# A change to a kernel

A Trainium2 kernel in Tile. Each change is traced through the code before it is run; then its result is given, and at the end why.

## The inputs

From the reference program:

~~~python
D_MODEL = 1024
BATCH = 1
SEQ = 2048
DEPTH = 1
LRU_HEADS = 16
LRU_HEAD_DIM = 64
D_LRU = LRU_HEADS * LRU_HEAD_DIM
SC_GROUPS = 8
SC_GROUP_DIM = 64
D_SC = SC_GROUPS * SC_GROUP_DIM
D_MIX = D_LRU + D_SC
D_IN = 2 * D_LRU + 3 * D_SC
LRU_CONV_WIDTH = 4
SC_CONV_WIDTH = 3
RG_C = 8.0
D_FF = 3 * D_MODEL
FFN_CONV_WIDTH = 3
EPS = 1e-6
kernel_name = "hymba_style_rglru_shortconv_convffn"
_drawn_inputs = setup_inputs
def setup_inputs(seed: int = 0) -> dict:
    key = jax.random.key(seed)
    ks = jax.random.split(key, 20)
    f32 = jnp.float32
    res_scale = (2.0 * DEPTH) ** -0.5
    x = jax.random.normal(ks[0], (BATCH, SEQ, D_MODEL), f32)
    norm1_g = 1.0 + 0.02 * jax.random.normal(ks[1], (DEPTH, D_MODEL), f32)
    w_in = jax.random.normal(ks[2], (DEPTH, D_MODEL, D_IN), f32) * D_MODEL ** -0.5
    lru_conv_w = jax.random.normal(ks[3], (DEPTH, LRU_CONV_WIDTH, D_LRU), f32) * LRU_CONV_WIDTH ** -0.5
    lru_conv_b = 0.02 * jax.random.normal(ks[4], (DEPTH, D_LRU), f32)
    lru_wa = jax.random.normal(ks[5], (DEPTH, LRU_HEADS, LRU_HEAD_DIM, LRU_HEAD_DIM), f32) * LRU_HEAD_DIM ** -0.5
    lru_ba = 0.02 * jax.random.normal(ks[6], (DEPTH, D_LRU), f32)
    lru_wx = jax.random.normal(ks[7], (DEPTH, LRU_HEADS, LRU_HEAD_DIM, LRU_HEAD_DIM), f32) * LRU_HEAD_DIM ** -0.5
    lru_bx = 0.02 * jax.random.normal(ks[8], (DEPTH, D_LRU), f32)
    u = jax.random.uniform(ks[9], (DEPTH, D_LRU), f32, minval=0.9, maxval=0.999)
    a0 = u ** (1.0 / RG_C)
    lru_lambda = jnp.log(a0) - jnp.log1p(-a0)
    sc_conv_w = jax.random.normal(ks[10], (DEPTH, SC_CONV_WIDTH, D_SC), f32) * SC_CONV_WIDTH ** -0.5
    w_out = jax.random.normal(ks[11], (DEPTH, D_MIX, D_MODEL), f32) * D_MIX ** -0.5 * res_scale
    norm2_g = 1.0 + 0.02 * jax.random.normal(ks[12], (DEPTH, D_MODEL), f32)
    w_up = jax.random.normal(ks[13], (DEPTH, D_MODEL, 2 * D_FF), f32) * D_MODEL ** -0.5
    ffn_conv_w = jax.random.normal(ks[14], (DEPTH, FFN_CONV_WIDTH, 2 * D_FF), f32) * FFN_CONV_WIDTH ** -0.5
    w_down = jax.random.normal(ks[15], (DEPTH, D_FF, D_MODEL), f32) * D_FF ** -0.5 * res_scale
    final_g = 1.0 + 0.02 * jax.random.normal(ks[16], (D_MODEL,), f32)
    return {"x": x, "norm1_g": norm1_g, "w_in": w_in, "lru_conv_w": lru_conv_w,
            "lru_conv_b": lru_conv_b, "lru_wa": lru_wa, "lru_ba": lru_ba, "lru_wx": lru_wx,
            "lru_bx": lru_bx, "lru_lambda": lru_lambda, "sc_conv_w": sc_conv_w, "w_out": w_out,
            "norm2_g": norm2_g, "w_up": w_up, "ffn_conv_w": ffn_conv_w, "w_down": w_down,
            "final_g": final_g}
def setup_inputs(seed=0):
    import zlib
    import numpy as np
    out = dict(_drawn_inputs(seed))
    spreads = {}
    factors = {'norm1_g': 3.493,
     'lru_ba': 55.859,
     'lru_bx': 57.883,
     'norm2_g': 17.363,
     'final_g': 8.176,
     'lru_conv_b': 5.713}
    for name, (base, spread) in spreads.items():
        noise = np.random.default_rng([zlib.crc32(name.encode()), seed]).standard_normal(out[name].shape)
        drawn = base * np.exp(spread * noise) if base else spread * noise
        out[name] = __import__('jax').numpy.asarray(drawn.astype(out[name].dtype))
    for name, factor in factors.items():
        out[name] = (out[name] * factor).astype(out[name].dtype)
    return out
~~~

## The kernel

This version passes the check below. Parts that the changes do not touch are left out, as marked.

~~~python
from contextlib import ExitStack
import concourse.bass as bass
import concourse.tile as tile
from concourse import mybir
from concourse._compat import with_exitstack
F32 = mybir.dt.float32
F32R = mybir.dt.float32r
AF = mybir.ActivationFunctionType
ALU = mybir.AluOpType
P = 128
D = 1024
S = 2048
KC = D // P
T = 1024
NB = 512
NH = S // T
NLRU = 8
NSC = 4
NFF = 24
UNITS = [(u[0], int(u[1])) for u in "L0 L1 S0 L2 L3 S1 L4 L5 S2 L6 L7 S3".split()]
EPS = 1e-6
HP = 120
HW = 90
WARM = 11
NOUT = NLRU + NSC
NI = NFF // 2
W_OPS = ["W21", "W11", "W22", "W12"]
S_OPS = ["S1", "S2", "S3", "S4"]
F_OPS = ["B11", "B21", "B22", "T1", "T2", "T3", "T4"]
SWEEPS = [
    ("W11", "B11", True),
    ("S1", "T1", False),
    ("S2", "T2", True),
    ("W12", "B21", False),
    ("S3", "T3", True),
    ("S4", "B22", False),
    ("W22", "T4", True),
]
TAKEN = [
# ... lines 40 to 47 left out
PLACE = {"11": (0, 0), "12": (0, 1), "21": (1, 0), "22": (1, 1)}
O_G1, O_G2, O_GF = 0, 8, 16
O_LCW = 24
O_LCB = O_LCW + 32
O_BA = O_LCB + 8
O_BX = O_BA + 8
O_LAM = O_BX + 8
O_SCW = O_LAM + 8
O_FCW = O_SCW + 12
NPAR = O_FCW + 144
# ... lines 58 to 69 left out
):
    nc = tc.nc
    ctx.enter_context(tc.manual_schedule(engines={mybir.EngineType.PE, mybir.EngineType.SP}))
    cp = ctx.enter_context(tc.tile_pool(name="cp", bufs=1))
    sb = ctx.enter_context(tc.tile_pool(name="sb", bufs=1))
    ub = ctx.enter_context(tc.tile_pool(name="ub", bufs=1))
    dr = ctx.enter_context(tc.tile_pool(name="dr", bufs=1, space=bass.MemoryType.DRAM))
    pp = ctx.enter_context(tc.tile_pool(name="pp", bufs=8, space=bass.MemoryType.PSUM))
    prm = cp.tile([P, NPAR], F32, name="prm")
    nc.sync.dma_start(prm, par)
    ones = cp.tile([P, P], F32, name="ones")
    nc.gpsimd.memset(ones, 1.0 / D)
    ones_r = cp.tile([P, P], F32R, name="ones_r")
    nc.scalar.activation(ones_r, ones, AF.Copy)
    eps = cp.tile([P, 1], F32, name="eps")
    nc.gpsimd.memset(eps, EPS)
    c8 = cp.tile([P, NLRU], F32, name="c8")
    nc8 = cp.tile([P, NLRU], F32, name="nc8")
    xl_halo = cp.tile([P, NLRU, 3], F32, name="xl_halo")
    h_last = cp.tile([P, NLRU], F32, name="h_last")
    p_halo = cp.tile([P, NSC, 2], F32, name="p_halo")
    u_halo = cp.tile([P, 2 * NFF, 2], F32, name="u_halo")
    y_d = [[dr.tile([P, T], F32, name=f"y_d{h}_{k}") for k in range(NOUT)] for h in range(NH)]
    f_d = [{o: [dr.tile([P, 2, NB], F32, name=f"f_d{h}_{o}_{k}") for k in range(NI // 2)] for o in F_OPS} for h in range(NH)]
    s_d = {o: [dr.tile([P, 2, NB], F32, name=f"s_d{o}_{k}") for k in range(NI // 2)] for o in S_OPS}
    x2_d = [[dr.tile([2, P, T], F32, name=f"x2_d{h}_{m}") for m in range(KC // 2)] for h in range(NH)]
    x3_d = [dr.tile([2, P, T], F32, name=f"x3_d{m}") for m in range(KC // 2)]
    def col(o):
        return prm[:, o : o + 1]
    def page(name, tag, bufs):
        return sb.tile([P, 2, NB], F32, name=name, tag=tag, bufs=bufs)
    def act(name):
        return page(name, "act", 28)
    def wpage(name):
        return page(name, "w", 10)
    def tmp(name):
        return page(name, "tmp", 7)
    def big(name, side):
        return ub.tile([P, T + 3], F32, name=name, tag="ab"[side], bufs=2)
    def raw_tile(name):
        return sb.tile([P, 6, NB], F32, name=name, tag="wr", bufs=2)
    def pst(name):
        return pp.tile([P, NB], F32, name=name, tag="ps")
    def pst2(name):
        return [pst(f"{name}_b{b}") for b in range(T // NB)]
    def flat(t):
        return t.rearrange("p a b -> p (a b)")
    def r32(ap):
        return ap.bitcast(F32R)
    def blk(b):
        return slice(b * NB, (b + 1) * NB)
    def decay_rates():
        z = cp.tile([P, NLRU], F32, name="dz")
        t = cp.tile([P, NLRU], F32, name="dt")
        e = cp.tile([P, NLRU], F32, name="de")
        s2 = cp.tile([P, NLRU], F32, name="ds2")
# ... lines 126 to 133 left out
        for _ in range(3):
# ... lines 135 to 146 left out
        nc.vector.tensor_scalar(nc8, t, -8.0, None, ALU.mult)
    waiting = []
    def defer(n, dst, src):
        waiting.append([n, dst, src])
    def tick():
        for w in waiting:
            w[0] -= 1
        while waiting and waiting[0][0] <= 0:
            _, dst, src = waiting.pop(0)
            nc.sync.dma_start(dst, src)
    def split(hi, lo, src):
        nc.scalar.activation(r32(hi), src, AF.Copy)
        nc.vector.tensor_tensor(r32(lo), src, hi, ALU.subtract)
    def mm3(ps, w, x, first, last):
        (whi, wlo), (xhi, xlo) = w, x
        for i, (a, b) in enumerate(((whi, xhi), (whi, xlo), (wlo, xhi))):
            nc.tensor.matmul(ps, r32(a), r32(b), start=(first and i == 0), stop=(last and i == 2))
    gate_raw = {}
    def load_parts(src, name, parts, gate=None):
        tile_ = raw_tile(f"wr_{name}")
        raw = flat(tile_)
        hi = flat(wpage(f"wh_{name}"))
        lo = flat(wpage(f"wl_{name}"))
        n = T // parts
        for i in range(parts):
            ks = slice(i * n, (i + 1) * n)
            nc.sync.dma_start(raw[:, ks], src[:, ks])
            with tc.high_priority(offset=HW):
                split(hi[:, ks], lo[:, ks], raw[:, ks])
            if gate is not None and i == 0:
                gate_raw[gate] = tile_[:, 4, : 2 * P]
                nc.sync.dma_start(gate_raw[gate], w_gate[gate])
            yield hi, lo
    def load_weights(src, name, gate=None):
        out = next(load_parts(src, name, 1, gate))
        tick()
        return out
    def wcol(hl, k):
        s = slice(k * P, (k + 1) * P)
        return hl[0][:, s], hl[1][:, s]
    def product_step(ps, w, x, first, last):
        (whi, wlo), (xhi, xlo) = w, x
        for i, (a, b) in enumerate(((whi, xhi), (whi, xlo), (wlo, xhi))):
            for t in range(T // NB):
                nc.tensor.matmul(
                    ps[t], r32(a), r32(b[:, blk(t)]), start=(first and i == 0), stop=(last and i == 2)
                )
    def product(ps, wts, acts):
        n = len(acts)
        for k in range(n):
            product_step(ps, wcol(wts, k), acts[k], k == 0, k == n - 1)
    def add_square(acc, src, first, name, eng):
        if first:
            nc.scalar.activation(acc, src, AF.Square)
        else:
            sq = flat(tmp(f"sq_{name}"))[:, : src.shape[-1]]
            nc.scalar.activation(sq, src, AF.Square)
            eng.tensor_tensor(acc, acc, sq, ALU.add)
    def mean_split(acc, name):
        n = acc.shape[-1]
        hi = flat(tmp(f"rh_{name}"))[:, :n]
        lo = flat(tmp(f"rl_{name}"))[:, :n]
        with tc.high_priority(offset=HP):
            split(hi, lo, acc)
        return hi, lo
    def inv_rms(acc, name, parts=None):
        n = acc.shape[-1]
        terms = parts or mean_split(acc, name)
        pss = [pst(f"ms_{name}_{t}") for t in range(0, n, NB)]
        for i, x in enumerate(terms):
            for b, p in enumerate(pss):
                nc.tensor.matmul(p, ones_r, r32(x[:, blk(b)]), start=i == 0, stop=i == len(terms) - 1)
        with tc.high_priority(offset=HP):
            y = flat(tmp(f"ry_{name}"))[:, :n]
            for b, p in enumerate(pss):
                nc.scalar.activation(y[:, blk(b)], p, AF.Abs_reciprocal_sqrt, bias=eps)
                nc.vector.scalar_tensor_tensor(acc[:, blk(b)], p, EPS, y[:, blk(b)], ALU.add, ALU.mult)
            nc.vector.scalar_tensor_tensor(acc, acc, -0.5, y, ALU.mult, ALU.mult)
            nc.vector.scalar_tensor_tensor(acc, acc, 1.5, y, ALU.add, ALU.mult)
        return acc
    def with_halo(name, n, half, store, side):
        t = big(name, side)
        if half == 0:
            nc.gpsimd.memset(t[:, 0:n], 0.0)
        else:
            nc.gpsimd.tensor_copy(t[:, 0:n], store)
        return t
    def keep_halo(t, n, half, store):
        if half < NH - 1:
            nc.gpsimd.tensor_copy(store, t[:, T : T + n])
    def conv(dst, src, taps, o_w, bias=None):
        last = taps - 1
        if bias is None:
# ... lines 240 to 244 left out
    def lru_conv(c, half, ps, rs):
        xl = with_halo(f"xl{half}_{c}", 3, half, xl_halo[:, c, :], c % 2)
        evac(xl[:, 3 : 3 + T], ps, rs)
        keep_halo(xl, 3, half, xl_halo[:, c, :])
        cv = flat(act(f"cv{half}_{c}"))
        conv(cv, xl, 4, O_LCW + 4 * c, bias=col(O_LCB + c))
        xc = (flat(act(f"xch{half}_{c}")), flat(act(f"xcl{half}_{c}")))
        split(xc[0], xc[1], cv)
        return xc, cv
    def lru_gate(c, half, ps, rs):
        g = flat(act(f"g{half}_{c}"))
        evac(g, ps, rs)
        return g
    def gate_weights(c, half):
        raw = gate_raw[c]
        gw = flat(act(f"gw{half}_{c}"))
        hi, lo = gw[:, 0 : 2 * P], gw[:, 2 * P : 4 * P]
        with tc.high_priority(offset=HW):
            split(hi, lo, raw)
        return hi, lo
    def lru_gates(c, half, xc, gw):
        pss = []
        for g, name in enumerate("ri"):
            ps = pst2(f"z{name}{half}_{c}")
            product_step(ps, wcol(gw, g), xc, True, True)
            pss.append(ps)
        return pss
# ... lines 272 to 274 left out
        with tc.high_priority(offset=HP):
# ... lines 276 to 294 left out
    def in_product(o, half, acts):
        ps = pst2(f"zin{half}_{o}")
        product(ps, load_weights(w_in[o], f"in{half}_{o}", o - NLRU if NLRU <= o < 2 * NLRU else None), acts)
        return ps
    def evac(dst, ps, rs):
        with tc.high_priority(offset=HP):
            for b, p in enumerate(ps):
                nc.vector.tensor_tensor(dst[:, blk(b)], p, rs[:, blk(b)], ALU.mult)
# ... lines 303 to 319 left out
    def x_prep(half, k, parts=1):
        x = (flat(act(f"x{half}_{k}")) if half == 0 else big(f"x{half}_{k}", k % 2))[:, :T]
        hi = flat(act(f"xh{half}_{k}"))
        lo = flat(act(f"xl{half}_{k}"))
        g = col(O_G1 + k)
        n = T // parts
        for i in range(parts):
            ts = slice(i * n, (i + 1) * n)
            nc.sync.dma_start(x[:, ts], xT[k, :, half * T + i * n : half * T + (i + 1) * n])
            nc.scalar.activation(r32(hi[:, ts]), x[:, ts], AF.Copy, scale=g)
            nc.vector.scalar_tensor_tensor(r32(lo[:, ts]), x[:, ts], g, hi[:, ts], ALU.mult, ALU.subtract)
        return hi, lo, x
    def x_square(half, k, acc, x):
        add_square(acc, x, k == 0, f"a{half}_{k}", nc.vector)
    def first_product(unit):
        kind, c = unit
        return c if kind == "L" else 20 + c
    def in_phase(half, acts, acc, between):
        if half == 0:
            acts = []
            loads = [load_parts(w_in[o], f"in{half}_{o}", KC // 2, g) for o, g in ((0, None), (NLRU, 0))]
            wts = [None, None]
            pss = [pst2(f"zin{half}_{o}") for o in (0, NLRU)]
            xs = []
            for k in range(KC):
                for i, ld in enumerate(loads):
                    wts[i] = next(ld, wts[i])
                hi, lo, x = x_prep(half, k, 2 if k == 0 else 1)
                acts.append((hi, lo))
                xs.append(x)
                for ps, wt in zip(pss, wts):
                    product_step(ps, wcol(wt, k), acts[k], k == 0, k == KC - 1)
            for k in range(KC):
                x_square(half, k, acc, xs[k])
        else:
            pss = [in_product(o, half, acts) for o in (0, NLRU)]
        parts = mean_split(acc, f"a{half}")
        gw = gate_weights(0, half)
        ps_2 = in_product(1, half, acts) if half == 0 else None
        rs = inv_rms(acc, f"a{half}", parts)
        xc, cv = lru_conv(0, half, pss[0], rs)
        if half == 0:
            decay_rates()
        cur = (xc, cv, lru_gate(0, half, pss[1], rs))
        ps_n = None
        for n, (kind, c) in enumerate(UNITS):
            nxt = UNITS[n + 1] if n + 1 < len(UNITS) else None
            if kind == "L":
                if len(cur) < 3:
                    cur = (*cur, lru_gate(c, half, in_product(NLRU + c, half, acts), rs))
                xc, cv, g = cur
                ps_n = ps_2 or in_product(first_product(nxt), half, acts)
                ps_2 = None
                ps_g = in_product(NLRU + nxt[1], half, acts) if n == 0 else None
                if n > 0:
                    gw = gate_weights(c, half)
                gates = lru_gates(c, half, xc, gw)
                if nxt[0] == "L":
                    cur = lru_conv(nxt[1], half, ps_n, rs)
                    if ps_g is not None:
                        cur = (*cur, lru_gate(nxt[1], half, ps_g, rs))
                y = lru_scan(c, half, cv, g, *gates)
            else:
                pr = sc_first(c, half, acts, rs, ps_n)
                y = sc_second(c, half, acts, rs, pr)
                if nxt is not None:
                    ps_n = in_product(first_product(nxt), half, acts)
                    cur = lru_conv(nxt[1], half, ps_n, rs)
            defer(4, y_d[half][n], y)
            between(n)
    def load_k2(src, spilled, t, k, name, ypage):
        raw = raw_tile(f"wr_{name}_{k}")
        w = raw[:, 0:4, :].rearrange("p (k a) c -> p k (a c)", k=2)
        nc.sync.dma_start(w, src[k : k + 2].rearrange("k p m -> p k m"))
        for i in range(2):
            nc.sync.dma_start(raw[:, 4 + i, :], spilled[k + i][:, blk(t)])
        tick()
        out = []
        for i in range(2):
            hi = flat(wpage(f"wh_{name}_{k + i}"))
            lo = flat(wpage(f"wl_{name}_{k + i}"))
            yb = ypage(f"yb_{name}_{k + i}")
            with tc.high_priority(offset=HW):
                split(yb[:, 0, :], yb[:, 1, :], raw[:, 4 + i, :])
                split(hi, lo, w[:, i, :])
            out.append(((hi, lo), yb))
        return out
    def project(half, nk, src, spilled, name, residual, done, beside, late=None, last_k=0):
        step = 0
        for t in range(T // NB):
            pss = [pst(f"{name}{half}_{t}_{i}") for i in range(KC)]
            fin = last_k if t == T // NB - 1 else 0
            held = []
            res = None
            def steps(k, wt, yb, ms):
                for m in ms:
                    mm3(pss[m], wcol(wt, m), (yb[:, 0, :], yb[:, 1, :]), k == 0, k == nk - 1)
            wts = None
            for k in range(nk):
                if k % 2 == 0:
                    wts = load_k2(src, spilled, t, k, f"{name}{half}_{t}", act if last_k else wpage)
                wt, yb = wts[k % 2]
                if k == nk - 4:
                    res = [residual(t, i) for i in range(KC // 2)]
                if t > 0 and late is not None and k < 3:
                    if k == 2:
                        late()
                    steps(k, wt, yb, range(KC - 1))
                    held.append((k, wt, yb))
                    if k == 2:
                        for h in held:
                            steps(*h, (KC - 1,))
                        held = []
                elif k >= nk - fin:
                    held.append((k, wt, yb))
                else:
                    steps(k, wt, yb, range(KC))
                beside(step)
                step += 1
            for i in range(KC // 2):
                for m in (2 * i, 2 * i + 1) if held else ():
                    for h in held:
                        steps(*h, (m,))
                    with tc.high_priority(offset=HP):
                        nc.vector.tensor_tensor(res[i][:, m % 2, :], pss[m], res[i][:, m % 2, :], ALU.add)
                    done(t, i, res[i], m % 2)
                if not held:
                    with tc.high_priority(offset=HP):
                        for m in range(2):
                            nc.vector.tensor_tensor(res[i][:, m, :], pss[2 * i + m], res[i][:, m, :], ALU.add)
                    done(t, i, res[i], None)
    def add_squares(acc, t, i, r, name):
        a = acc[:, blk(t)]
        sq = tmp(f"sq_{name}_{t}_{i}")
        nc.scalar.activation(flat(sq), flat(r), AF.Square)
        if i == 0:
            nc.vector.tensor_tensor(a, sq[:, 0, :], sq[:, 1, :], ALU.add)
        else:
            nc.vector.tensor_tensor(a, a, sq[:, 0, :], ALU.add)
            nc.vector.tensor_tensor(a, a, sq[:, 1, :], ALU.add)
    def res_page(name, side):
        return ub.tile([P, 2, NB], F32, name=name, tag="ab"[side], bufs=2)
    def x_residual(half):
        def get(t, i):
            r = res_page(f"xr{half}_{t}_{i}", i % 2)
            o = half * T + t * NB
            nc.sync.dma_start(r, xT[2 * i : 2 * i + 2, :, o : o + NB].rearrange("m p c -> p m c"))
            return r
        return get
    def x2_residual(half, alloc):
        def get(t, i):
            r = alloc(f"x2r{half}_{t}_{i}")
            nc.sync.dma_start(r, x2_d[half][i][:, :, blk(t)].rearrange("m p c -> p m c"))
            return r
        return get
    def store_pair(dst, t, r, when=1):
        defer(when, dst[:, :, blk(t)].rearrange("m p c -> p m c"), r)
    def h_prep(half, k, rs):
        a = big(f"ha{half}_{k}", 0)[:, :T]
        b = big(f"hb{half}_{k}", 0)[:, :T]
        for t, kk in ((a, k), (b, k + 4)):
            nc.sync.dma_start(t, x2_d[half][kk // 2][kk % 2])
            nc.vector.scalar_tensor_tensor(t, t, col(O_G2 + kk), rs, ALU.mult, ALU.mult)
        c = flat(tmp(f"hc{half}_{k}"))
        q = flat(tmp(f"hq{half}_{k}"))[:, :NB]
        t0, t1 = blk(0), blk(1)
        nc.vector.tensor_tensor(c[:, t0], a[:, t0], a[:, t1], ALU.subtract)
        nc.vector.scalar_tensor_tensor(c[:, t1], c[:, t0], -1.0, b[:, t1], ALU.mult, ALU.subtract)
        nc.vector.tensor_tensor(a[:, t1], b[:, t1], a[:, t1], ALU.subtract)
        nc.vector.scalar_tensor_tensor(q, c[:, t1], -1.0, b[:, t0], ALU.mult, ALU.subtract)
        out = {}
        for t, names in ((a, ("B11", "T3")), (b, ("B21", "B22")), (c, ("T1", "T2"))):
            hi, lo = act(f"hh{names[0]}{half}_{k}"), act(f"hl{names[0]}{half}_{k}")
            split(flat(hi), flat(lo), t)
            for i, n in enumerate(names):
                out[n] = (hi[:, i, :], lo[:, i, :])
        t4 = act(f"ht{half}_{k}")
        split(t4[:, 0, :], t4[:, 1, :], q)
        out["T4"] = (t4[:, 0, :], t4[:, 1, :])
        return out
    def up_weights(half, j):
        n = f"up{half}_{j}"
        raw = raw_tile(f"wr_{n}")
        for dst, ch in ((raw[:, 1:4:2, :], j), (raw[:, 0:3:2, :], NFF + j)):
            nc.sync.dma_start(dst, w_up[ch].rearrange("p (h c) -> p h c", h=2))
        tick()
        def two(lo_i, hi_i, name):
            src = raw[:, lo_i : hi_i + 1 : hi_i - lo_i, :]
            hi, lo = wpage(f"wh{name}_{n}"), wpage(f"wl{name}_{n}")
            split(hi, lo, src)
            return [(hi[:, i, :], lo[:, i, :]) for i in range(2)]
        def add(o, a, b):
            nc.vector.tensor_tensor(raw[:, o, :], raw[:, a, :], raw[:, b, :], ALU.add)
        add(4, 2, 0)
        w11, s1 = two(1, 4, "a")
        add(5, 4, 1)
        w12, s2 = two(3, 5, "b")
        add(1, 1, 0)
        s3, w22 = two(1, 2, "c")
        add(0, 5, 3)
        d = wpage(f"whd_{n}")
        split(d[:, 0, :], d[:, 1, :], raw[:, 0, :])
        return {"W11": w11, "W12": w12, "W22": w22, "S1": s1, "S2": s2, "S3": s3, "S4": (d[:, 0, :], d[:, 1, :])}
    class Pair:
        def __init__(self, half, j, hs, wt):
            self.half, self.j, self.hs, self.wt = half, j, hs, wt
            self.x, self.a, self.c = None, None, None
        def run(self, ps, w, x, first, last):
            hi, lo = self.wt[w]
            for k in range(4):
                s = slice(k * P, (k + 1) * P)
                f, l = first and k == 0, last and k == 3
                for i, (p, o) in enumerate(((hi, 0), (hi, 1), (lo, 0))):
# ... lines 533 to 539 left out
                    )
        def copy(self, dst):
            with tc.high_priority(offset=HP):
                nc.scalar.activation(dst, self.x, AF.Copy)
        def add(self, dst, ps):
            with tc.high_priority(offset=HP):
                nc.vector.tensor_tensor(dst, ps, dst, ALU.add)
# ... lines 547 to 555 left out
        def sum1(self):
            self.c = pst(f"zc{self.half}_{self.j}")
            self.run(self.c, "S1", "T1", True, False)
        def second(self):
            a = pst(f"za{self.half}_{self.j}")
            self.run(a, "W12", "B21", True, True)
            self.add(self.g[0], a)
        def middle(self, between):
            self.run(self.x, "S2", "T2", False, False)
            self.copy(self.g[1])
            between()
            self.run(self.x, "S3", "T3", False, False)
            self.copy(self.n[1])
            self.add(self.n[1], self.c)
        def fourth(self):
            self.run(self.x, "W22", "T4", False, True)
            self.copy(self.n[0])
            keep_halo(self.un, 2, self.half, u_halo[:, NFF + self.j, :])
        def end(self):
            self.run(self.c, "S4", "B22", False, True)
            self.add(self.g[1], self.c)
            keep_halo(self.ug, 2, self.half, u_halo[:, self.j, :])
    even = []
    def up_rest(half, j, ug, un):
        cg, cu = flat(tmp(f"cg{half}_{j}")), flat(tmp(f"cu{half}_{j}"))
        conv(cu, un, 3, O_FCW + 3 * (NFF + j))
        conv(cg, ug, 3, O_FCW + 3 * j)
        nc.scalar.activation(cg, cg, AF.Gelu_apprx_tanh)
        nc.vector.scalar_tensor_tensor(cu, cg, -1.0, cu, ALU.mult, ALU.mult)
        when = {NFF - 2: 3, NFF - 1: 6}.get(j, 1)
        i = j // 2
        def put(op, src):
            defer(when, f_d[half][op][i // 2][:, i % 2, :], src)
        t0, t1 = blk(0), blk(1)
        if j % 2 == 0:
            put("B11", cu[:, t0])
            even.append(cu)
            return
        a, b, c, d = even.pop(), cu, cg, flat(tmp(f"tt{half}_{j}"))
        put("B21", b[:, t0])
        put("B22", b[:, t1])
        nc.vector.tensor_tensor(c[:, t0], a[:, t0], a[:, t1], ALU.subtract)
        nc.vector.tensor_tensor(d[:, t0], b[:, t1], a[:, t1], ALU.subtract)
        nc.vector.scalar_tensor_tensor(c[:, t1], c[:, t0], -1.0, b[:, t1], ALU.mult, ALU.subtract)
        nc.vector.scalar_tensor_tensor(d[:, t1], c[:, t1], -1.0, b[:, t0], ALU.mult, ALU.subtract)
        put("T1", c[:, t0])
        put("T2", c[:, t1])
        put("T3", d[:, t0])
        put("T4", d[:, t1])
    def up_phase(half, hs, between):
        wts = [up_weights(half, 0), up_weights(half, 1)]
        cur = Pair(half, 0, hs, wts[0])
        cur.begin()
        cur.sum1()
        for j in range(NFF):
            if j + 2 < NFF:
                wts.append(up_weights(half, j + 2))
            nxt = Pair(half, j + 1, hs, wts[j + 1]) if j + 1 < NFF else None
            if nxt is None:
                cur.middle(cur.sum1)
                cur.second()
                cur.fourth()
            else:
                cur.middle(cur.second)
                nxt.begin()
                cur.fourth()
                if j + 2 < NFF:
                    nxt.sum1()
            cur.end()
            up_rest(half, j, cur.ug, cur.un)
            cur = nxt
            between(j)
    def down_sums(i):
        a, b, c = tmp(f"sa{i}"), tmp(f"sb{i}"), tmp(f"sc{i}")
        for o, dst in zip(W_OPS, (a[:, 0, :], a[:, 1, :], b[:, 0, :], b[:, 1, :])):
            nc.sync.dma_start(dst, w_down[W_OPS.index(o), i // 2].rearrange("p (k c) -> p k c", k=2)[:, i % 2, :])
        add = nc.vector.tensor_tensor
        add(c[:, 0, :], a[:, 0, :], b[:, 0, :], ALU.add)
        add(c[:, 1, :], c[:, 0, :], a[:, 1, :], ALU.add)
        add(a[:, 0, :], a[:, 0, :], a[:, 1, :], ALU.add)
        add(b[:, 1, :], c[:, 1, :], b[:, 1, :], ALU.add)
        for o, src in zip(S_OPS, (c[:, 0, :], c[:, 1, :], a[:, 0, :], b[:, 1, :])):
            defer(3, s_d[o][i // 2][:, i % 2, :], src)
    def sums_at(first, i0, also=None):
        def between(n):
            if also is not None:
                also(n)
            if first <= n < first + NI // 2:
                down_sums(i0 + n - first)
        return between
    def sweeps(half, wsrc, fsrc, ni, name, residual, done, beside, tail=0):
        keep = None
        res = {}
        step = 0
        for s, (wo, fo, on_x) in enumerate(SWEEPS):
            if s == 0:
                xs = [pst(f"{name}x{half}_{m}") for m in range(4)]
            ps = xs if on_x else [pst(f"{name}y{half}_{s}_{m}") for m in range(4)]
            first, last = s == 0 or not on_x, s == len(SWEEPS) - 1
            held = []
            def mm(ms, wt, ft, i, k):
                for m in ms:
                    c = slice(m * P, (m + 1) * P)
                    w = (wt[0][:, k, c], wt[1][:, k, c])
                    for n, (p, x) in enumerate(((w[0], ft[0]), (w[0], ft[1]), (w[1], ft[0]))):
                        nc.tensor.matmul(
                            ps[m],
                            r32(p),
                            r32(x[:, k, :]),
                            start=first and i == 0 and n == 0,
                            stop=(last or not on_x) and i == ni - 1 and n == 2,
                            skip_group_check=True,
                        )
            for i2 in range(ni // 2):
                raw = raw_tile(f"wr_{name}{half}_{s}_{i2}")
                nc.sync.dma_start(raw[:, 0:2, :], wsrc(wo, i2))
                nc.sync.dma_start(raw[:, 2:4, :], fsrc[fo][i2])
                tick()
                parts = []
                with tc.high_priority(offset=HW):
                    for o, n in ((0, "w"), (2, "f")):
                        hi, lo = wpage(f"{n}h_{name}{half}_{s}_{i2}"), wpage(f"{n}l_{name}{half}_{s}_{i2}")
                        split(hi, lo, raw[:, o : o + 2, :])
                        parts.append((hi, lo))
                if i2 == 1:
                    for key, _, _ in TAKEN[s]:
                        if key not in res:
                            res[key] = [residual(key, p) for p in range(2)]
                for k in range(2):
                    if last and 2 * i2 + k >= ni - tail:
                        held.append((*parts, 2 * i2 + k, k))
                    else:
                        mm(range(4), *parts, 2 * i2 + k, k)
                beside(step)
                step += 1
            for m in range(4):
                for h in held:
                    mm((m,), *h)
                for key, sign, final in TAKEN[s]:
                    r = res[key][m // 2][:, m % 2, :]
                    with tc.high_priority(offset=HP):
                        nc.vector.tensor_tensor(r, r, ps[m], ALU.add if sign > 0 else ALU.subtract)
                    if final:
                        done(key, m, res[key][m // 2])
    def nothing(_):
        pass
    warm = pst("warm")
    for i in range(WARM):
        nc.tensor.matmul(warm[:, :P], ones, ones, start=True, stop=True)
    def acc_tile(name):
        return flat(tmp(f"ss_{name}"))
    ss1 = [None, None]
    ss2 = [None, None]
    ss1[0] = acc_tile("a0")
    in_phase(0, None, ss1[0], sums_at(3, 0))
    x1 = []
    ss1[1] = acc_tile("a1")
    ss2[0] = acc_tile("b0")
    def x1_beside(s):
        if s in (4, 5, 6, 7, 16, 17, 18, 19):
            hi, lo, x = x_prep(1, len(x1))
            x_square(1, len(x1), ss1[1], x)
            x1.append((hi, lo))
    def out_done(half):
        def done(t, i, r, part):
            store_pair(x2_d[half][i], t, r)
            add_squares(ss2[half], t, i, r, f"b{half}")
        return done
    project(0, NOUT, w_out, y_d[0], "o", x_residual(0), out_done(0), x1_beside)
    rs2 = [[], []]
    def late_mean(acc, name, out, first):
        held = []
        def between(n):
            if n == first:
                held.append(mean_split(acc, name))
            elif n == first + 1:
                out.append(inv_rms(acc, name, held[0]))
        return between
    in_phase(1, x1, ss1[1], sums_at(3, NI // 2, late_mean(ss2[0], "b0", rs2[0], 1)))
    hs = [[], []]
    ss2[1] = acc_tile("b1")
    def h_beside(half, at):
        def beside(s):
            if s in at:
                hs[half].append(h_prep(half, len(hs[half]), rs2[half][0]))
        return beside
    project(1, NOUT, w_out, y_d[1], "o", x_residual(1), out_done(1), h_beside(0, (3, 6, 16, 18)))
    up_phase(0, hs[0], late_mean(ss2[1], "b1", rs2[1], 1))
    ss3 = acc_tile("c0")
    def down_w(o, i2):
        if o in W_OPS:
            return w_down[W_OPS.index(o), i2].rearrange("p (k c) -> p k c", k=2)
        return s_d[o][i2]
    def down_residual(half, alloc):
        def get(key, p):
            mh, t = PLACE[key]
            r = alloc(key, f"x2r{half}_{key}_{p}")
            nc.sync.dma_start(r, x2_d[half][2 * mh + p][:, :, blk(t)].rearrange("m p c -> p m c"))
            return r
        return get
    def down0_done(key, m, r):
        if m % 2 == 0:
            return
        mh, t = PLACE[key]
        store_pair(x3_d[2 * mh + m // 2], t, r, 2 if key == "21" else 4)
        add_squares(ss3, t, 0 if key in ("11", "22") and m == 1 else 1, r, f"c0{key}{m}")
    sweeps(
        0,
        down_w,
        f_d[0],
        NI,
        "d",
        down_residual(0, lambda key, n: res_page(n, "21 12".split().index(key)) if key in ("21", "12") else act(n)),
        down0_done,
        h_beside(1, (4, 12, 25, 34)),
    )
    rs3 = []
    up_phase(1, hs[1], late_mean(ss3, "c0", rs3, 1))
    def scaled(ap, m, rs):
        nc.vector.scalar_tensor_tensor(ap, ap, col(O_GF + m), rs, ALU.mult, ALU.mult)
    accl = [flat(tmp(f"ss_l{t}"))[:, :NB] for t in range(2)]
    kept = {}
    terms = []
    def down1_beside(s):
        if s >= 4 and s % 4 == 0 and s // 4 <= KC // 2:
            i = s // 4 - 1
            for m in range(2):
                t = act(f"fx{i}_{m}")
                nc.sync.dma_start(flat(t), x3_d[i][m])
                scaled(flat(t), 2 * i + m, rs3[0])
                defer(1, yT[2 * i + m, :, 0:T], flat(t))
        if s == 6 * (NI // 2) + 1:
            finish_block(1, inv_rms(accl[1], "l1"))
    def finish_block(t, rs):
        for key in ("12", "22") if t else ("11", "21"):
            mh = PLACE[key][0]
            for p, r in enumerate(kept[key]):
# ... lines 793 to 796 left out
                defer(4, yT[c : c + 2, :, o : o + NB].rearrange("m p c -> p m c"), r)
    def down1_done(key, m, r):
        t = PLACE[key][1]
        if m % 2 == 0:
            kept.setdefault(key, []).append(r)
        with tc.high_priority(offset=HP if key == "21" else 0):
            if key == "21" and m == 3:
                sq = flat(tmp("sq_last"))[:, :NB]
                nc.scalar.activation(sq, r[:, 1, :], AF.Square)
                terms.extend(mean_split(sq, "l2"))
                return
            add_square(accl[t], r[:, m % 2, :], key in ("11", "22") and m == 0, f"l{key}_{m}", nc.vector)
            if key == "21" and m == 2:
                terms.extend(mean_split(accl[0], "l0"))
    sweeps(1, down_w, f_d[1], NI, "d", down_residual(1, lambda key, n: act(n)), down1_done, down1_beside, tail=4)
    finish_block(0, inv_rms(accl[0], "l0", terms))
    while waiting:
        tick()
def _cols(a):
    import numpy as np
    a = np.asarray(a)
    return a.reshape(-1, P).T
def _taps(a):
    import numpy as np
    a = np.asarray(a)
    k, c = a.shape
    return a.reshape(k, c // P, P).transpose(2, 1, 0).reshape(P, -1)
def _arrange(i):
    import numpy as np
    f = {k: np.asarray(v) for k, v in i.items()}
    x = f["x"]
    out = {}
    out["xT"] = x[0].T.reshape(KC, P, S)
    out["w_in"] = f["w_in"][0].reshape(KC, P, 28, P).transpose(2, 1, 0, 3).reshape(28, P, D)
    wg = np.zeros((NLRU, P, 2, P), x.dtype)
    for g, name in enumerate(("lru_wa", "lru_wx")):
        w = f[name][0].reshape(NLRU, 2, 64, 64)
        wg[:, 0:64, g, 0:64] = w[:, 0]
        wg[:, 64:128, g, 64:128] = w[:, 1]
    out["w_gate"] = wg.reshape(NLRU, P, 2 * P)
    w = f["w_out"][0].reshape(NOUT, P, D)
    out["w_out"] = w[[c if kind == "L" else NLRU + c for kind, c in UNITS]]
    w = f["w_down"][0].reshape(NI // 2, 2, 2, P, 2, NB)
    out["w_down"] = np.stack(
        [w[:, :, kh, :, mh].transpose(0, 2, 1, 3).reshape(NI // 2, P, T) for mh, kh in ((1, 0), (0, 0), (1, 1), (0, 1))]
    )
    out["w_up"] = f["w_up"][0].reshape(KC, P, 2 * NFF, P).transpose(2, 1, 0, 3).reshape(2 * NFF, P, D)
    out["par"] = np.concatenate(
        [
            _cols(f["norm1_g"][0]),
            _cols(f["norm2_g"][0]),
            _cols(f["final_g"]),
            _taps(f["lru_conv_w"][0]),
            _cols(f["lru_conv_b"][0]),
            _cols(f["lru_ba"][0]),
            _cols(f["lru_bx"][0]),
            _cols(f["lru_lambda"][0]),
            _taps(f["sc_conv_w"][0]),
            _taps(f["ffn_conv_w"][0]),
        ],
        axis=1,
    )
    return {k: np.ascontiguousarray(v) for k, v in out.items()}
_INS = ["xT", "w_in", "w_gate", "w_out", "w_up", "w_down", "par"]
def kernel(**inputs):
    import numpy as np
    import concourse.bacc as bacc
    from concourse.bass_utils import run_bass_kernel_spmd
# ... lines 865 to 867 left out
    for name in _INS:
        a = arranged[name]
        arrays[f"in_{name}"] = a
        args.append(nc.dram_tensor(f"in_{name}", a.shape, mybir.dt.from_np(a.dtype), kind="ExternalInput").ap())
    args.append(nc.dram_tensor("out_yT", (KC, P, S), F32, kind="ExternalOutput").ap())
# ... lines 873 to 878 left out
~~~

## The check

Each version is built for the chip and then run in the instruction-level simulator with its race detector on. The run must end, and the outputs must be finite and agree with the reference within bounds. A version can fail by a data race, a semaphore race, a deadlock, NaN or inf, wrong values, a read of memory that it has not written, or a refusal by the build. The simulator fills memory that was never written with NaN and refuses most reads of bytes that still belong to an earlier tile. Tile gives a tile its slot at its first write; tiles of one tag take their slots in the order in which the code first writes them, while other ready work may be reordered; a deadlock over slots is found when the kernel is built.

## Change 1, to the kernel above

~~~diff
--- before.py
+++ after.py
@@ -24,6 +24,7 @@
 WARM = 11
 NOUT = NLRU + NSC
 NI = NFF // 2
+NO = NOUT // 2
 W_OPS = ["W21", "W11", "W22", "W12"]
 S_OPS = ["S1", "S2", "S3", "S4"]
 F_OPS = ["B11", "B21", "B22", "T1", "T2", "T3", "T4"]
@@ -89,9 +90,12 @@
     h_last = cp.tile([P, NLRU], F32, name="h_last")
     p_halo = cp.tile([P, NSC, 2], F32, name="p_halo")
     u_halo = cp.tile([P, 2 * NFF, 2], F32, name="u_halo")
-    y_d = [[dr.tile([P, T], F32, name=f"y_d{h}_{k}") for k in range(NOUT)] for h in range(NH)]
-    f_d = [{o: [dr.tile([P, 2, NB], F32, name=f"f_d{h}_{o}_{k}") for k in range(NI // 2)] for o in F_OPS} for h in range(NH)]
-    s_d = {o: [dr.tile([P, 2, NB], F32, name=f"s_d{o}_{k}") for k in range(NI // 2)] for o in S_OPS}
+    def blocks(name, ops, n):
+        return {o: [dr.tile([P, 2, NB], F32, name=f"{name}_{o}_{k}") for k in range(n // 2)] for o in ops}
+    y_d = [blocks(f"y_d{h}", F_OPS, NO) for h in range(NH)]
+    f_d = [blocks(f"f_d{h}", F_OPS, NI) for h in range(NH)]
+    so_d = blocks("so_d", S_OPS, NO)
+    sd_d = blocks("sd_d", S_OPS, NI)
     x2_d = [[dr.tile([2, P, T], F32, name=f"x2_d{h}_{m}") for m in range(KC // 2)] for h in range(NH)]
     x3_d = [dr.tile([2, P, T], F32, name=f"x3_d{m}") for m in range(KC // 2)]
     def col(o):
@@ -151,8 +155,9 @@
     def tick():
         for w in waiting:
             w[0] -= 1
-        while waiting and waiting[0][0] <= 0:
-            _, dst, src = waiting.pop(0)
+        due = [w for w in waiting if w[0] <= 0]
+        waiting[:] = [w for w in waiting if w[0] > 0]
+        for _, dst, src in due:
             nc.sync.dma_start(dst, src)
     def split(hi, lo, src):
         nc.scalar.activation(r32(hi), src, AF.Copy)
@@ -385,69 +390,25 @@
                 if nxt is not None:
                     ps_n = in_product(first_product(nxt), half, acts)
                     cur = lru_conv(nxt[1], half, ps_n, rs)
-            defer(4, y_d[half][n], y)
+            if n % 2 == 0:
+                put(y_d[half], 4, n // 2, "B11", y[:, blk(0)])
+                even = y
+            else:
+                c, d = flat(tmp(f"yc{half}_{n}")), flat(tmp(f"yd{half}_{n}"))
+                combine(y_d[half], 4, n // 2, even, y, c, d)
             between(n)
-    def load_k2(src, spilled, t, k, name, ypage):
-        raw = raw_tile(f"wr_{name}_{k}")
-        w = raw[:, 0:4, :].rearrange("p (k a) c -> p k (a c)", k=2)
-        nc.sync.dma_start(w, src[k : k + 2].rearrange("k p m -> p k m"))
-        for i in range(2):
-            nc.sync.dma_start(raw[:, 4 + i, :], spilled[k + i][:, blk(t)])
-        tick()
-        out = []
-        for i in range(2):
-            hi = flat(wpage(f"wh_{name}_{k + i}"))
-            lo = flat(wpage(f"wl_{name}_{k + i}"))
-            yb = ypage(f"yb_{name}_{k + i}")
-            with tc.high_priority(offset=HW):
-                split(yb[:, 0, :], yb[:, 1, :], raw[:, 4 + i, :])
-                split(hi, lo, w[:, i, :])
-            out.append(((hi, lo), yb))
-        return out
-    def project(half, nk, src, spilled, name, residual, done, beside, late=None, last_k=0):
-        step = 0
-        for t in range(T // NB):
-            pss = [pst(f"{name}{half}_{t}_{i}") for i in range(KC)]
-            fin = last_k if t == T // NB - 1 else 0
-            held = []
-            res = None
-            def steps(k, wt, yb, ms):
-                for m in ms:
-                    mm3(pss[m], wcol(wt, m), (yb[:, 0, :], yb[:, 1, :]), k == 0, k == nk - 1)
-            wts = None
-            for k in range(nk):
-                if k % 2 == 0:
-                    wts = load_k2(src, spilled, t, k, f"{name}{half}_{t}", act if last_k else wpage)
-                wt, yb = wts[k % 2]
-                if k == nk - 4:
-                    res = [residual(t, i) for i in range(KC // 2)]
-                if t > 0 and late is not None and k < 3:
-                    if k == 2:
-                        late()
-                    steps(k, wt, yb, range(KC - 1))
-                    held.append((k, wt, yb))
-                    if k == 2:
-                        for h in held:
-                            steps(*h, (KC - 1,))
-                        held = []
-                elif k >= nk - fin:
-                    held.append((k, wt, yb))
-                else:
-                    steps(k, wt, yb, range(KC))
-                beside(step)
-                step += 1
-            for i in range(KC // 2):
-                for m in (2 * i, 2 * i + 1) if held else ():
-                    for h in held:
-                        steps(*h, (m,))
-                    with tc.high_priority(offset=HP):
-                        nc.vector.tensor_tensor(res[i][:, m % 2, :], pss[m], res[i][:, m % 2, :], ALU.add)
-                    done(t, i, res[i], m % 2)
-                if not held:
-                    with tc.high_priority(offset=HP):
-                        for m in range(2):
-                            nc.vector.tensor_tensor(res[i][:, m, :], pss[2 * i + m], res[i][:, m, :], ALU.add)
-                    done(t, i, res[i], None)
+    def put(dst, when, i, op, src):
+        defer(when, dst[op][i // 2][:, i % 2, :], src)
+    def combine(dst, when, i, a, b, c, d):
+        t0, t1 = blk(0), blk(1)
+        nc.vector.tensor_tensor(c[:, t0], a[:, t0], a[:, t1], ALU.subtract)
+        nc.vector.tensor_tensor(d[:, t0], b[:, t1], a[:, t1], ALU.subtract)
+        nc.vector.scalar_tensor_tensor(c[:, t1], c[:, t0], -1.0, b[:, t1], ALU.mult, ALU.subtract)
+        nc.vector.scalar_tensor_tensor(d[:, t1], c[:, t1], -1.0, b[:, t0], ALU.mult, ALU.subtract)
+        for op, src in zip(
+            ("T1", "T2", "B21", "T3", "B22", "T4"), (c[:, t0], c[:, t1], b[:, t0], d[:, t0], b[:, t1], d[:, t1])
+        ):
+            put(dst, when, i, op, src)
     def add_squares(acc, t, i, r, name):
         a = acc[:, blk(t)]
         sq = tmp(f"sq_{name}_{t}_{i}")
@@ -459,17 +420,13 @@
             nc.vector.tensor_tensor(a, a, sq[:, 1, :], ALU.add)
     def res_page(name, side):
         return ub.tile([P, 2, NB], F32, name=name, tag="ab"[side], bufs=2)
-    def x_residual(half):
-        def get(t, i):
-            r = res_page(f"xr{half}_{t}_{i}", i % 2)
+    def x_residual(half, alloc):
+        def get(key, p):
+            mh, t = PLACE[key]
+            r = alloc(key, f"xr{half}_{key}_{p}")
+            c = 4 * mh + 2 * p
             o = half * T + t * NB
-            nc.sync.dma_start(r, xT[2 * i : 2 * i + 2, :, o : o + NB].rearrange("m p c -> p m c"))
-            return r
-        return get
-    def x2_residual(half, alloc):
-        def get(t, i):
-            r = alloc(f"x2r{half}_{t}_{i}")
-            nc.sync.dma_start(r, x2_d[half][i][:, :, blk(t)].rearrange("m p c -> p m c"))
+            nc.sync.dma_start(r, xT[c : c + 2, :, o : o + NB].rearrange("m p c -> p m c"))
             return r
         return get
     def store_pair(dst, t, r, when=1):
@@ -583,25 +540,11 @@
         nc.scalar.activation(cg, cg, AF.Gelu_apprx_tanh)
         nc.vector.scalar_tensor_tensor(cu, cg, -1.0, cu, ALU.mult, ALU.mult)
         when = {NFF - 2: 3, NFF - 1: 6}.get(j, 1)
-        i = j // 2
-        def put(op, src):
-            defer(when, f_d[half][op][i // 2][:, i % 2, :], src)
-        t0, t1 = blk(0), blk(1)
         if j % 2 == 0:
-            put("B11", cu[:, t0])
+            put(f_d[half], when, j // 2, "B11", cu[:, blk(0)])
             even.append(cu)
-            return
-        a, b, c, d = even.pop(), cu, cg, flat(tmp(f"tt{half}_{j}"))
-        put("B21", b[:, t0])
-        put("B22", b[:, t1])
-        nc.vector.tensor_tensor(c[:, t0], a[:, t0], a[:, t1], ALU.subtract)
-        nc.vector.tensor_tensor(d[:, t0], b[:, t1], a[:, t1], ALU.subtract)
-        nc.vector.scalar_tensor_tensor(c[:, t1], c[:, t0], -1.0, b[:, t1], ALU.mult, ALU.subtract)
-        nc.vector.scalar_tensor_tensor(d[:, t1], c[:, t1], -1.0, b[:, t0], ALU.mult, ALU.subtract)
-        put("T1", c[:, t0])
-        put("T2", c[:, t1])
-        put("T3", d[:, t0])
-        put("T4", d[:, t1])
+        else:
+            combine(f_d[half], when, j // 2, even.pop(), cu, cg, flat(tmp(f"tt{half}_{j}")))
     def up_phase(half, hs, between):
         wts = [up_weights(half, 0), up_weights(half, 1)]
         cur = Pair(half, 0, hs, wts[0])
@@ -625,23 +568,23 @@
             up_rest(half, j, cur.ug, cur.un)
             cur = nxt
             between(j)
-    def down_sums(i):
+    def sums(src, dst, i):
         a, b, c = tmp(f"sa{i}"), tmp(f"sb{i}"), tmp(f"sc{i}")
-        for o, dst in zip(W_OPS, (a[:, 0, :], a[:, 1, :], b[:, 0, :], b[:, 1, :])):
-            nc.sync.dma_start(dst, w_down[W_OPS.index(o), i // 2].rearrange("p (k c) -> p k c", k=2)[:, i % 2, :])
+        for o, t in zip(W_OPS, (a[:, 0, :], a[:, 1, :], b[:, 0, :], b[:, 1, :])):
+            nc.sync.dma_start(t, src[W_OPS.index(o), i // 2].rearrange("p (k c) -> p k c", k=2)[:, i % 2, :])
         add = nc.vector.tensor_tensor
         add(c[:, 0, :], a[:, 0, :], b[:, 0, :], ALU.add)
         add(c[:, 1, :], c[:, 0, :], a[:, 1, :], ALU.add)
         add(a[:, 0, :], a[:, 0, :], a[:, 1, :], ALU.add)
         add(b[:, 1, :], c[:, 1, :], b[:, 1, :], ALU.add)
-        for o, src in zip(S_OPS, (c[:, 0, :], c[:, 1, :], a[:, 0, :], b[:, 1, :])):
-            defer(3, s_d[o][i // 2][:, i % 2, :], src)
-    def sums_at(first, i0, also=None):
+        for o, t in zip(S_OPS, (c[:, 0, :], c[:, 1, :], a[:, 0, :], b[:, 1, :])):
+            put(dst, 2, i, o, t)
+    def sums_at(at, also=None):
         def between(n):
             if also is not None:
                 also(n)
-            if first <= n < first + NI // 2:
-                down_sums(i0 + n - first)
+            if n in at:
+                sums(*at[n])
         return between
     def sweeps(half, wsrc, fsrc, ni, name, residual, done, beside, tail=0):
         keep = None
@@ -707,21 +650,40 @@
     ss1 = [None, None]
     ss2 = [None, None]
     ss1[0] = acc_tile("a0")
-    in_phase(0, None, ss1[0], sums_at(3, 0))
+    in_phase(0, None, ss1[0], sums_at({n: (w_out, so_d, n - 2) if n < 2 + NO else (w_down, sd_d, n - 2 - NO) for n in range(2, 11)}))
     x1 = []
     ss1[1] = acc_tile("a1")
     ss2[0] = acc_tile("b0")
     def x1_beside(s):
-        if s in (4, 5, 6, 7, 16, 17, 18, 19):
+        if s % 2 == 0 and 2 <= s <= 2 * KC:
             hi, lo, x = x_prep(1, len(x1))
             x_square(1, len(x1), ss1[1], x)
             x1.append((hi, lo))
-    def out_done(half):
-        def done(t, i, r, part):
-            store_pair(x2_d[half][i], t, r)
-            add_squares(ss2[half], t, i, r, f"b{half}")
+    def wsrc(w, sums):
+        def get(o, i2):
+            if o in W_OPS:
+                return w[W_OPS.index(o), i2].rearrange("p (k c) -> p k c", k=2)
+            return sums[o][i2]
+        return get
+    def store_done(dst, acc, name):
+        def done(key, m, r):
+            if m % 2 == 0:
+                return
+            mh, t = PLACE[key]
+            store_pair(dst[2 * mh + m // 2], t, r, 2 if key == "21" else 4)
+            add_squares(acc, t, 0 if key in ("11", "22") and m == 1 else 1, r, f"{name}{key}{m}")
         return done
-    project(0, NOUT, w_out, y_d[0], "o", x_residual(0), out_done(0), x1_beside)
+    out_w = wsrc(w_out, so_d)
+    sweeps(
+        0,
+        out_w,
+        y_d[0],
+        NO,
+        "o",
+        x_residual(0, lambda key, n: act(n)),
+        store_done(x2_d[0], ss2[0], "b0"),
+        x1_beside,
+    )
     rs2 = [[], []]
     def late_mean(acc, name, out, first):
         held = []
@@ -731,7 +693,12 @@
             elif n == first + 1:
                 out.append(inv_rms(acc, name, held[0]))
         return between
-    in_phase(1, x1, ss1[1], sums_at(3, NI // 2, late_mean(ss2[0], "b0", rs2[0], 1)))
+    in_phase(
+        1,
+        x1,
+        ss1[1],
+        sums_at({n: (w_down, sd_d, n + 1) for n in range(2, 11)}, late_mean(ss2[0], "b0", rs2[0], 1)),
+    )
     hs = [[], []]
     ss2[1] = acc_tile("b1")
     def h_beside(half, at):
@@ -739,13 +706,21 @@
             if s in at:
                 hs[half].append(h_prep(half, len(hs[half]), rs2[half][0]))
         return beside
-    project(1, NOUT, w_out, y_d[1], "o", x_residual(1), out_done(1), h_beside(0, (3, 6, 16, 18)))
+    def res_alloc(key, n):
+        return res_page(n, 1) if key == "12" else tmp(n) if key == "21" else act(n)
+    sweeps(
+        1,
+        out_w,
+        y_d[1],
+        NO,
+        "o",
+        x_residual(1, res_alloc),
+        store_done(x2_d[1], ss2[1], "b1"),
+        h_beside(0, (2, 6, 10, 15)),
+    )
     up_phase(0, hs[0], late_mean(ss2[1], "b1", rs2[1], 1))
     ss3 = acc_tile("c0")
-    def down_w(o, i2):
-        if o in W_OPS:
-            return w_down[W_OPS.index(o), i2].rearrange("p (k c) -> p k c", k=2)
-        return s_d[o][i2]
+    down_w = wsrc(w_down, sd_d)
     def down_residual(half, alloc):
         def get(key, p):
             mh, t = PLACE[key]
@@ -753,12 +728,6 @@
             nc.sync.dma_start(r, x2_d[half][2 * mh + p][:, :, blk(t)].rearrange("m p c -> p m c"))
             return r
         return get
-    def down0_done(key, m, r):
-        if m % 2 == 0:
-            return
-        mh, t = PLACE[key]
-        store_pair(x3_d[2 * mh + m // 2], t, r, 2 if key == "21" else 4)
-        add_squares(ss3, t, 0 if key in ("11", "22") and m == 1 else 1, r, f"c0{key}{m}")
     sweeps(
         0,
         down_w,
@@ -766,7 +735,7 @@
         NI,
         "d",
         down_residual(0, lambda key, n: res_page(n, "21 12".split().index(key)) if key in ("21", "12") else act(n)),
-        down0_done,
+        store_done(x3_d, ss3, "c0"),
         h_beside(1, (4, 12, 25, 34)),
     )
     rs3 = []
@@ -821,6 +790,11 @@
     a = np.asarray(a)
     k, c = a.shape
     return a.reshape(k, c // P, P).transpose(2, 1, 0).reshape(P, -1)
+def _blocks(w, n):
+    import numpy as np
+    w = w.reshape(n // 2, 2, 2, P, 2, NB)
+    at = ((1, 0), (0, 0), (1, 1), (0, 1))
+    return np.stack([w[:, :, kh, :, mh].transpose(0, 2, 1, 3).reshape(n // 2, P, T) for mh, kh in at])
 def _arrange(i):
     import numpy as np
     f = {k: np.asarray(v) for k, v in i.items()}
@@ -835,11 +809,8 @@
         wg[:, 64:128, g, 64:128] = w[:, 1]
     out["w_gate"] = wg.reshape(NLRU, P, 2 * P)
     w = f["w_out"][0].reshape(NOUT, P, D)
-    out["w_out"] = w[[c if kind == "L" else NLRU + c for kind, c in UNITS]]
-    w = f["w_down"][0].reshape(NI // 2, 2, 2, P, 2, NB)
-    out["w_down"] = np.stack(
-        [w[:, :, kh, :, mh].transpose(0, 2, 1, 3).reshape(NI // 2, P, T) for mh, kh in ((1, 0), (0, 0), (1, 1), (0, 1))]
-    )
+    out["w_out"] = _blocks(w[[c if kind == "L" else NLRU + c for kind, c in UNITS]], NO)
+    out["w_down"] = _blocks(f["w_down"][0], NI)
     out["w_up"] = f["w_up"][0].reshape(KC, P, 2 * NFF, P).transpose(2, 1, 0, 3).reshape(2 * NFF, P, D)
     out["par"] = np.concatenate(
         [
~~~

### Trace

**Step 1. The diff, hunk by hunk.**
- `NO = 6` is added.
- `y_d` becomes per half seven operands of three `[P, 2, NB]` DRAM tiles. `s_d` splits into `so_d` (3 tiles per op) and `sd_d` (6 per op).
- `tick` now stores every due entry, not only a due prefix.
- `in_phase`: even units put B11. Odd units take two more `tmp` pages and defer six stores, all at 4.
- `load_k2`, `project` and `x2_residual` go. `put` and `combine` are shared. `x_residual` is keyed by `PLACE`.
- `down_sums` becomes `sums`, deferred by 2. `sums_at` takes a table.
- Both output projections become `sweeps(..., NO, "o", ...)`: 7 sweeps of 3 steps, 21 steps. Beside steps, residual tags (`act`, `b`, `tmp`) and host `_blocks` change.

**Step 2. Names and closures.** `even = y` makes `even` local to `in_phase`. Unit 0 sets it before unit 1 reads it, and `up_rest` still uses the outer list. `put` and `combine` are defined before the first call at the bottom. `w_out` becomes `[4, 3, P, T]`, and `wsrc` and `sums` index it as `[op, i2]`. The names `sa0` to `sa5` now occur twice, but the slots follow the tag `tmp`.

**Step 3. Layout.** `_blocks` reshapes to `(n//2, 2, 2, P, 2, NB)`, so the chunk is 4·i2 + 2·k + kh. On the chip, unit n goes to i = n//2, written at `[i // 2][:, i % 2, :]`, with even n as kh 0 and odd n as kh 1. Both agree, and the row order by `UNITS` is kept. The residual reads channels `4 * mh + 2 * p`, and the store goes to `dst[2 * mh + m // 2]`, which matches.

**Step 4. Are the signs right for an activation that is not negated?** `combine` gives c0 = B11−B12, c1 = −c0−B22, d0 = B22−B12 and d1 = −c1−B21. `sums` gives W21+W22, that plus W11, W21+W11, and the second plus W12. Worked through, the chain gives plus the product for row 1 and minus it for row 2. The up phase shows this: its second half comes out negated, and `cg, -1.0, cu` undoes that. The hidden value used by the down projection is then the true one, so the signs in `TAKEN` (values left out) already serve true activations. `y` is true too, so they carry over.

**Step 5. Who writes each operand before it is read?** `so_d`: the first table gives n = 2..7 → i = 0..5. `sd_d`: n = 8..10 → i = 0..2, then in half 1 `n + 1` → 3..11. All twelve are written. The tightest read is B11 with i2 = 2, at sweep step 2. Its last part is put at n = 10 with 4 ticks. Unit 11 has two further input products (20+c was done at n = 10), so 2 ticks. Steps 0 and 1 give two more, and the store precedes the load of step 2. T1 with i2 = 2 is loaded at step 5; it was put after n = 11 and is stored at step 3. Every `so_d` entry is stored by unit 8.

**Step 6. First writes of the square sums.** With this sweep order, 11 is complete after sweep 3, 22 after 4, 12 after 5 and 21 after 6. `store_done` starts column block 0 with 11 and block 1 with 22, each before 21 or 12 adds. `TAKEN` is left out, but the down projection used the same function.

**Step 7. `tmp` (7 slots) in the input phase.** Half 1 is tighter: `ss1[1]` and `ss2[0]` stay live.
- End of n = 1: `yc`, `yd`, `rh`, `rl` are added, 6 live.
- n = 2 has 3 ticks, so `yc` and `yd` (4) stay. One slot remains for the short-conv unit. Its body is left out, so its need for `tmp` cannot be counted.
- `between(2)`: `inv_rms` takes `ry` as the seventh, then `rh`, `rl`, `ry` go. `sums` takes 3: 2+2+3 = 7, exact. Its loads on SP wait only for matmuls whose weights were loaded earlier.
- n = 3: tick 1 stores `yc` and `yd`, tick 2 the sums.
- n = 4: after two ticks the sums of n = 3 are out, so the scan has 3 slots. The passing code left 2 at such places, since its sums were deferred by 3, so two ticks did not store them. After n = 4: 7 live.
- n = 5: ticks 1 and 2 store the sums and the pair of n = 3. A short-conv page may wait until then, but those stores need only weight loads and splits, not that page. No cycle is visible.
- n = 10 repeats n = 4 with 3 free. At n = 11, two ticks store the sums of n = 10.

**Step 8. `act` (28).** Sweeps of half 0: 16 pages for `x1` plus at most 8 residuals, 24. Sweeps of half 1: `h_prep` takes 7 each, 28 for four. At step 10: 14 + 7 = 21, plus 4 residuals = 25. At step 15 the last seven need the pages of 22. These were deferred after step 14 and are stored at the tick of step 18. Can SP reach step 18 while `h_prep` waits? Its own loads go to tag `a`, free by then, and the sweep loads use `wr` and `w` only. It can. The pages of 11 leave at the tick of step 15.

**Step 9. `tmp` and `ub` in those sweeps.** At step 19 the 21 residual takes two `tmp` pages beside `ss2[1]`, `rs2[0]`, `hc` and `hq`: 6, with one for a square. Key 12 holds both `b` slots while `h_prep` uses only `a`. In half 0 `x_prep` uses `a` and `b` and the residuals use `act`, so nothing collides.

**Step 10. PSUM and order.** `sweeps` holds 4 banks for x and 4 for y, as in the down projection. Each bank has one open group, started by its first matmul. `x1_beside` fires at 2, 4, ..., 16: eight chunks. `h_beside` fires four times. `rs2[0]` exists after unit 2 of half 1. Replacing the prefix rule in `tick` can only issue stores earlier, and the tile dependencies order those.

**Step 11. Weighing.** No printed line gives a race, an unwritten read or a wrong operand. The riskiest new access is the load of B11 part 2 at step 2, closed by `put(y_d[half], 4, ...)` and the four ticks before it. The remaining danger is a slot deadlock at unit 2 of half 1, where one `tmp` slot is left for code that is not printed. The forecast is a pass.

Verdict before the run: it passes the check (chance of passing: 72 in 100).

### Result

The version passed the check. It also gave the right result on a Trainium2 chip.

## Why change 1 passed

A near version deadlocked:

~~~text
DeadlockException: Deadlock detected!
Tile pr0_2_2027 (needed by I-2028, InstMemset from kernel.py::234) is waiting for a slot of tag 'a' of pool 'ub' (bufs=2); all of that tag's slots are held by pr0_1_1438, xl0_4_1574.
Tile sb1_1200 (needed by I-1204, InstDMACopy from kernel.py::573) is waiting for a slot of tag 'tmp' of pool 'sb' (bufs=7); all of that tag's slots are held by sa0_1009, sa1_1199, sb0_1010, sc0_1011, ss_a0_271, yc0_3_1193, yd0_3_1194.
If the tiles on a line above must be live at the same time, raise bufs= for their tag or give some of them another tag.
  line 844, in kernel: with tile.TileContext(nc) as tc:
~~~

From that version to this one:

~~~diff
--- before.py
+++ after.py
@@ -156,6 +156,7 @@
         for w in waiting:
             w[0] -= 1
-        while waiting and waiting[0][0] <= 0:
-            _, dst, src = waiting.pop(0)
+        due = [w for w in waiting if w[0] <= 0]
+        waiting[:] = [w for w in waiting if w[0] > 0]
+        for _, dst, src in due:
             nc.sync.dma_start(dst, src)
     def split(hi, lo, src):
@@ -578,12 +579,11 @@
         add(b[:, 1, :], c[:, 1, :], b[:, 1, :], ALU.add)
         for o, t in zip(S_OPS, (c[:, 0, :], c[:, 1, :], a[:, 0, :], b[:, 1, :])):
-            put(dst, 3, i, o, t)
-    def sums_at(src, dst, at, also=None):
+            put(dst, 2, i, o, t)
+    def sums_at(at, also=None):
         def between(n):
             if also is not None:
                 also(n)
-            for i, m in enumerate(at):
-                if m == n:
-                    sums(src, dst, i)
+            if n in at:
+                sums(*at[n])
         return between
     def sweeps(half, wsrc, fsrc, ni, name, residual, done, beside, tail=0):
@@ -651,5 +651,5 @@
     ss2 = [None, None]
     ss1[0] = acc_tile("a0")
-    in_phase(0, None, ss1[0], sums_at(w_out, so_d, range(2, 2 + NO)))
+    in_phase(0, None, ss1[0], sums_at({n: (w_out, so_d, n - 2) if n < 2 + NO else (w_down, sd_d, n - 2 - NO) for n in range(2, 11)}))
     x1 = []
     ss1[1] = acc_tile("a1")
@@ -698,5 +698,5 @@
         x1,
         ss1[1],
-        sums_at(w_down, sd_d, (0, 1, 2, 2, 3, 4, 5, 5, 6, 7, 8, 8), late_mean(ss2[0], "b0", rs2[0], 1)),
+        sums_at({n: (w_down, sd_d, n + 1) for n in range(2, 11)}, late_mean(ss2[0], "b0", rs2[0], 1)),
     )
     hs = [[], []]
~~~

The tightest place is tag `tmp`, 7 slots, when `between(3)` runs `sums`. In half 0, `ss_a0` and the new pair `yc0_3`, `yd0_3` are live, so three pages fit only if the previous sums are gone. Unit 2 first puts B11 at 4, then its sums. Unit 3 gives two ticks. With `put(dst, 2, i, o, t)` the sums become due on the second. `due = [w for w in waiting if w[0] <= 0]` stores them although B11, still at 2, stands ahead. The total is then 3 + 3 = 6 in half 0, and 4 + 3 = 7 in half 1.

The near version put the sums at 3, leaving 1 after two ticks, and its prefix loop would have stopped at B11 anyway. So `sa0`, `sb0`, `sc0` stay: 1 + 2 + 3 = 6, `sa1` makes 7, and `sb1` waits, exactly the holders in the message. Its load sits on the manually scheduled SP stream, ahead of the later `tick()` whose stores would free slots. The rule comes from the message and the code's order of issue. The `pr0_2` line on tag `a` is likely a consequence. Either edit alone would leave the sums unstored at that point; not run.

The trace in hindsight. The forecast was right. Step 7 decided it. Its 2+2+3 = 7 is counted at `between(2)`, before any earlier sums exist; the same count recurs at `between(3)` of half 1, where it needs "tick 2 the sums". Step 7 does not name the rule in `tick` that allows this past B11, and step 10 treats that rule only as harmless for ordering. One false detail in step 7: at n = 5, "ticks 1 and 2 store the sums and the pair of n = 3"; both come due on tick 2 (2 ticks for the sums; 4, two of them spent in n = 4, for the pair). Step 11 calls the B11 load the riskiest access and fears a `tmp` deadlock at unit 2 of half 1; the near run did stop on `tmp` slots, but at `between(3)` of half 0. The `tmp` need of the short-conv unit and the ticks inside it rested on left-out lines, and steps 4 and 6 on `TAKEN`; the pass settles those doubts.

To carry over. When deferred stores with different delays share one list and their source pages share a tag, count live slots at each new allocation by running the list, including whether a later entry that is due can pass an earlier one that is not.
